# A change to a kernel

A Trainium2 kernel in Tile. Each change is traced through the code before it is run; then its result is given, and at the end why.

## The inputs

From the reference program:

~~~python
D_MODEL = 1024
BATCH = 1
SEQ = 1024
DEPTH = 1
RET_HEADS = 4
RET_DK = 256
RET_DV = 512
RET_CHUNK = 128
RET_QK_W = RET_HEADS * RET_DK
RET_V_W = RET_HEADS * RET_DV
ATT_GROUPS = ((128, 1), (512, 4), (2048, 16))
N_ATT_GROUPS = len(ATT_GROUPS)
ATT_HEADS_PER_GROUP = 4
ATT_HEAD_DIM = 128
ATT_GROUP_W = ATT_HEADS_PER_GROUP * ATT_HEAD_DIM
N_ATT_HEADS = N_ATT_GROUPS * ATT_HEADS_PER_GROUP
REL_BUCKETS = 32
REL_MAX_DIST = 2048
D_FF = 4 * D_MODEL
N_BRANCHES = 2
RMS_EPS = 1e-6
GN_EPS = 1e-5
ROPE_BASE = 10000.0
IN_SIZES = ([RET_QK_W, RET_QK_W, RET_V_W, RET_V_W]
            + [ATT_GROUP_W] * (3 * N_ATT_GROUPS)
            + [D_MODEL] * N_BRANCHES)
IN_COLS = sum(IN_SIZES)
IN_OFFSETS = [sum(IN_SIZES[:i + 1]) for i in range(len(IN_SIZES) - 1)]
kernel_name = "hybrid_retention_dilated_attn_block"
_drawn_inputs = setup_inputs
def setup_inputs(seed: int = 0) -> dict:
    key = jax.random.key(seed)
    ks = jax.random.split(key, 18)
    nrm = jax.random.normal
    f32 = jnp.float32
    return {
        "x": nrm(ks[0], (BATCH, SEQ, D_MODEL), f32),
        "c": nrm(ks[1], (BATCH, D_MODEL), f32),
        "w_ada": nrm(ks[2], (DEPTH, D_MODEL, 6 * D_MODEL), f32) * D_MODEL ** -0.5,
        "b_ada": nrm(ks[3], (DEPTH, 6 * D_MODEL), f32) * 0.02,
        "norm1_g": 1.0 + 0.02 * nrm(ks[4], (DEPTH, D_MODEL), f32),
        "w_in": nrm(ks[5], (DEPTH, D_MODEL, IN_COLS), f32) * D_MODEL ** -0.5,
        "rel_bias": nrm(ks[6], (REL_BUCKETS, N_ATT_HEADS), f32) * 0.5,
        "ret_gn_g": 1.0 + 0.02 * nrm(ks[7], (DEPTH, RET_V_W), f32),
        "ret_gn_b": 0.02 * nrm(ks[8], (DEPTH, RET_V_W), f32),
        "w_ret_out": nrm(ks[9], (DEPTH, RET_V_W, D_MODEL), f32) * RET_V_W ** -0.5,
        "w_att_out": nrm(ks[10], (DEPTH, ATT_GROUP_W, D_MODEL), f32) * ATT_GROUP_W ** -0.5,
        "w_o": nrm(ks[11], (DEPTH, D_MODEL, D_MODEL), f32) * D_MODEL ** -0.5,
        "norm2_g": 1.0 + 0.02 * nrm(ks[12], (DEPTH, D_MODEL), f32),
        "w_ff1": nrm(ks[13], (DEPTH, D_MODEL, D_FF), f32) * D_MODEL ** -0.5,
        "w_ff2": nrm(ks[14], (DEPTH, D_FF, D_MODEL), f32) * D_FF ** -0.5,
        "norm_f_g": 1.0 + 0.02 * nrm(ks[15], (D_MODEL,), f32),
    }
def setup_inputs(seed=0):
    import zlib
    import numpy as np
    out = dict(_drawn_inputs(seed))
    spreads = {}
    factors = {'norm1_g': 5.291,
     'ret_gn_g': 21.418,
     'ret_gn_b': 21.525,
     'norm2_g': 13.749,
     'norm_f_g': 21.063,
     'rel_bias': 14.762}
    for name, (base, spread) in spreads.items():
        noise = np.random.default_rng([zlib.crc32(name.encode()), seed]).standard_normal(out[name].shape)
        drawn = base * np.exp(spread * noise) if base else spread * noise
        out[name] = __import__('jax').numpy.asarray(drawn.astype(out[name].dtype))
    for name, factor in factors.items():
        out[name] = (out[name] * factor).astype(out[name].dtype)
    return out
~~~

## The kernel

This version passes the check below. Parts that the changes do not touch are left out, as marked.

~~~python
import itertools
import math
from contextlib import ExitStack
import numpy as np
import concourse.bass as bass
import concourse.tile as tile
from concourse import mybir
from concourse._compat import with_exitstack
F32 = mybir.dt.float32
F32R = mybir.dt.float32r
AF = mybir.ActivationFunctionType
ALU = mybir.AluOpType
AX = mybir.AxisListType
P = 128
# ... lines 15 to 21 left out
DFF = 4096
# ... lines 23 to 44 left out
class Steps:
# ... lines 46 to 49 left out
    def mark(self):
        self.marks.append(sum(len(loads) for loads, _, _ in self.steps))
    def add(self, body, loads=(), manual=False):
        self.steps.append((list(loads), body, manual))
    def run(self, pre):
# ... lines 55 to 70 left out
        def prepare(s, room, only=False):
# ... lines 72 to 74 left out
            while len(results[s]) < len(loads):
                prep = loads[len(results[s])][1]
                if getattr(prep, "weight", False):
# ... lines 78 to 84 left out
                results[s].append(prep(raws.pop(state["used"])))
# ... lines 86 to 99 left out
        for s, (loads, body, manual) in enumerate(self.steps):
# ... lines 101 to 103 left out
            if manual == "late":
# ... lines 105 to 111 left out
def block_kernel(ctx, tc, io, stop=None, dbg=None):
# ... lines 113 to 130 left out
    def ps_mm(name):
        return PS["p"].tile([P, 2, 512], F32, tag="mm", bufs=2, name=name)
# ... lines 133 to 149 left out
    def split_w(raw):
        hi = whl.tile([P, 1024], F32R, tag="wh", name=raw.name + "h")
        lo = whl.tile([P, 1024], F32R, tag="wl", name=raw.name + "l")
        nc.scalar.copy(hi, raw)
# ... lines 154 to 161 left out
            nc.tensor.matmul(o, wh, xl, start=False, stop=False, skip_group_check=skip)
        for o, (xh, xl) in zip(outs, xs):
            nc.tensor.matmul(o, wh, xh, start=False, stop=last, skip_group_check=skip)
    def wk(w, k):
        return w[0][:, k * P:(k + 1) * P], w[1][:, k * P:(k + 1) * P]
    ORDER = ("11", "s1", "s3", "s2", "12", "22", "s4")
    OPERAND = {"11": "11", "12": "21", "s1": "t1", "s2": "t2", "s3": "t3", "22": "t4", "s4": "22"}
    BANK = {"11": 0, "12": 0, "s1": 1, "s4": 1, "s2": 2, "s3": 3, "22": 3}
    class Blocks:
        def __init__(self, name, operands, slots, kept, place, sums, temps, out):
            self.name, self.x, self.slots, self.kept = name, operands, slots, kept
            self.place, self.sums, self.temps, self.out = place, sums, temps, out
            self.raw, self.w, self.ps, self.t, self.s = {}, {}, {}, {}, {}
            self.low = None
        def prep(self, *items):
            for q, n in items:
                b11, b12 = self.raw[q, 1][:, :512], self.raw[q, 1][:, 512:]
                b21, b22 = self.raw[q, 2][:, :512], self.raw[q, 2][:, 512:]
                if self.low and self.low[:2] == (q, {"s2": "s1", "s4": "s2"}.get(n)):
                    self.flush()
                if n[0] == "s":
                    if n == "s1":
                        self.s[q] = self.sums(f"{self.name}s{q}")
                    src = self.s[q][:, int(n == "s3")]
                    x, y = {"s1": (b21, b22), "s2": (src, b11), "s3": (b21, b11), "s4": (src, b12)}[n]
                    nc.vector.tensor_add(src, x, y)
                else:
                    src = {"11": b11, "12": b12, "22": b22}[n]
                kind = self.slots.pop(0)
                t = self.place(kind, f"{self.name}w{q}{n}")
                nc.scalar.copy(t[:, :512], src)
                self.flush()
                self.low = q, n, t, src
                self.w[q, n] = t, kind
        def flush(self):
            if self.low:
                _, _, t, src = self.low
                self.low = None
                nc.vector.tensor_sub(t[:, 512:], src, fv(t[:, :512]))
        def mm(self, q, n, ms=range(4)):
            if self.low and self.low[:2] == (q, n):
                self.flush()
            bank = BANK[n]
            ps = self.ps.setdefault(q, [None] * 4)
            if ps[bank] is None:
                ps[bank] = ps_s(f"{self.name}p{q}{bank}")
            t, kind = self.w[q, n]
            for m in ms:
                mm3([ps[bank]], (t[:, m * P:m * P + P], t[:, 512 + m * P:512 + m * P + P]), [self.x[OPERAND[n], m]],
                    m == 0 and n not in ("12", "s4", "22"), m == 3, True)
            if ms[-1] == 3 and self.kept(kind):
                self.slots.append(kind)
# ... lines 214 to 223 stand in the diff
                self.out(q, "22", v, d)
            elif n == "12":
                self.out(q, "11", a)
            elif n == "22":
                self.out(q, "21", c, u)
            elif n == "s4":
                self.out(q, "12", u, d)
        def run(self, items, sums, before=lambda q, n: None, after=lambda q, n: None, ahead=(), rate=lambda q: 9):
            items_ahead = lambda i: i + 1 < len(items) and items[i + 1][1] in ahead
            for i, (q, n) in enumerate(items):
                before(q, n)
                self.mm(q, n)
                if n in ahead:
                    self.post(q, n)
                for _ in range(min(rate(q), len(sums))):
                    if len(self.slots) < 2:
                        break
                    self.prep(sums.pop(0))
                if not items_ahead(i):
                    self.flush()
                if n not in ahead:
                    self.post(q, n)
                after(q, n)
    r0 = ExitStack()
    right0 = r0.enter_context(tc.tile_pool(name="right0", bufs=1, side="right"))
    cb = right0.tile([P, 1024], F32, name="cb")
    hpool_ctx = ExitStack()
    hpool = hpool_ctx.enter_context(tc.tile_pool(name="hpool", bufs=1))
    hh = [hpool.tile([P, S], F32R, name=f"hh{k}") for k in range(NK)]
    hl = [hpool.tile([P, S], F32R, name=f"hl{k}") for k in range(NK)]
    def halves(h, l):
        return [(h[:, :512], l[:, :512]), (h[:, 512:], l[:, 512:])]
    hx = [halves(hh[k], hl[k]) for k in range(NK)]
    decay = right0.tile([P, H * C], F32, name="decay")
    cs = right0.tile([P, 2, S], F32, name="cossin")
    x_ctx = ExitStack()
    xpool = x_ctx.enter_context(tc.tile_pool(name="xpool", bufs=1, reuse_waits="tile"))
    def x4(name, dt=F32):
        return xpool.tile([P, 1024], dt, tag="x", bufs=26, name=name)
    xt = [x4(f"xt{k}") for k in range(NK)]
    rb1 = x4("rb1")
    onehot = [x4("onehot0"), x4("onehot1")]
    rows = [x4("rows"), onehot[1][:, 384:]]
    brow_d = [dram.tile([12, 384], F32, name=f"browd{g}") for g in range(3)]
    bias_d = [[dram.tile([P, 384], F32, name=f"biasd{g}_{a}") for a in range(4)] for g in range(3)]
    early = {}
    def early_load(k):
        for i in (SC1 + k, SH1 + k):
            early[i] = x4(f"em{i}")
            nc.sync.dma_start(early[i], io["w_ada"][i])
        nc.sync.dma_start(xt[k], io["xT"][k])
# ... lines 275 to 342 left out
    def bias_rows(g):
        ps = ps_s(f"pb{g}")[:12, :384]
        nc.tensor.matmul(ps, rel[:33], bias_cut(onehot, g)[:33], start=True, stop=True)
        r = bias_cut(rows, g)[:12]
        nc.scalar.copy(r, ps)
# ... lines 348 to 357 left out
    def mod_prep(i):
        def prep(raw):
            nc.vector.scalar_tensor_tensor(raw, raw, 1.0, cb, op0=ALU.mult, op1=ALU.mult,
                                           accum_out=mods[:, i:i + 1])
            nc.vector.tensor_add(mods[:, i:i + 1], mods[:, i:i + 1], vec[:, VC_BADA + i:VC_BADA + i + 1])
        return prep
# ... lines 364 to 379 left out
    def proj_mm(ps, w, ks=range(NK)):
# ... lines 381 to 413 left out
    WN = ("11", "12", "22", "s1", "s2", "s3", "s4")
    wv_d = {n: [dram.tile([P, 1024], F32, name=f"wrv{n}{j}") for j in range(4)] for n in WN}
    ws_d = {n: [dram.tile([P, 1024], F32, name=f"wro{n}{j}") for j in range(4)] for n in WN}
    WB = {"s1": 2, "s3": 2, "11": 0, "12": 1, "22": 3}
    copies = [(d, src, n, j) for d, src in ((wv_d, "w_rv"), (ws_d, "w_ret_out"))
              for ns in (("s1", "s3"), ("11",), ("12",), ("22",)) for j in range(4) for n in ns]
    def copy_block():
        if copies:
            d, src, n, j = copies.pop(0)
            nc.sync.dma_start(d[n][j], io[src][WB[n], j])
            if n == "s3":
                quarter_sums(d, io[src], j)
    def quarter_sums(d, src, j):
        s1, s2, s3, s4 = (d[f"s{i}"][j] for i in (1, 2, 3, 4))
        def add(out, x):
            nc.gpsimd.dma_start(out, x, accum_op=ALU.add, max_dma_last_dim=8192)
        add(s1, src[3, j])
        add(s3, src[0, j])
        nc.gpsimd.dma_start(s2, s1)
        add(s2, src[0, j])
        nc.gpsimd.dma_start(s4, s2)
# ... lines 435 to 478 left out
    def jit_qk(i):
# ... lines 480 to 487 left out
        nc.scalar.copy(t[:, 0], src)
# ... lines 489 to 498 left out
    def s_kt(i):
# ... lines 500 to 503 left out
        ps = ps_s(f"sT{h}{c}")
# ... lines 505 to 519 left out
        nc.scalar.copy(sm, ps[:, :C])
        nc.vector.tensor_add(sm, sm, ps[:, C:2 * C])
        nc.vector.tensor_mul(sm, sm, decay[:, h * C:(h + 1) * C])
        nc.scalar.copy(smh, sm)
# ... lines 524 to 535 left out
    def on_T(h, c):
        po = ps_s(f"oT{h}{c}", (P, 4, P))
        on = hd["o", h, c]
        if c == 0:
            hd["on", h] = [etile(f"on{h}{e}") for e in range(4)]
        for e in range(4):
            nc.tensor.transpose(po[:, e, :], on[:, e * P:(e + 1) * P], ident)
        for e in range(4):
            nc.scalar.copy(hd["on", h][e][:, c * C:(c + 1) * C], po[:, e, :])
# ... lines 545 to 555 left out
    def chunk(h, c, ahead, w=None):
# ... lines 557 to 571 left out
        if c < NC - 1:
            kh, kl = hd["k", g]
            for i in range(2):
                kv = ps_s(f"kv{h}{c}{i}")
                mm3([kv], (kh[:, i, :], kl[:, i, :]), [(vh, vl)], True, True)
                kvs.append(kv)
# ... lines 578 to 580 left out
        for i, kv in enumerate(kvs):
            if g == 0:
                nc.scalar.copy(sh[:, i, :], kv)
# ... lines 584 to 600 left out
        for i in range(2) if g == 0 else ():
            nc.scalar.copy(st[:, i, :], kvs[i])
        if g > 0 and c < NC - 1:
            for i in range(2):
                nc.scalar.copy(sh[:, i, :], st[:, i, :])
# ... lines 606 to 619 left out
        on = p.tile([P, DV], F32, tag="on", bufs=1, name=f"onm{h}{c}")
# ... lines 621 to 633 left out
    def av_k(g, k, w):
# ... lines 635 to 648 left out
        for c in range(NC) if k == NK - 1 else ():
# ... lines 650 to 652 left out
            nc.scalar.copy(o, av[g][c])
            nc.sync.dma_start(va_d[g][c * C:(c + 1) * C], o)
    def split_first(raw):
        hi = whl.tile([P, 1024], F32R, tag="wh", name=raw.name + "h")
        lo = whl.tile([P, 1024], F32R, tag="wl", name=raw.name + "l")
        nc.scalar.copy(hi, raw)
        first["lows"].append(lambda: nc.vector.tensor_sub(lo, raw, fv(hi)))
        return hi, lo
    split_first.weight = True
    def av_first(kk):
        def body(ahead, w):
            for k in (2 * kk, 2 * kk + 1):
                if k == 0:
                    for j, rb in enumerate(first["rb"]):
                        nc.scalar.copy(rb1[:, 512 * j:512 * j + 512], rb)
# ... lines 668 to 702 left out
    def sums_of_h(name, ms=range(4)):
        low = None
        for m in ms:
# ... lines 706 to 718 left out
            else:
                r = o0
                nc.vector.scalar_tensor_tensor(r, o0, sh, o1, op0=ALU.add, op1=ALU.subtract)
            if name != "t4":
                t = x4(f"xa{name}{m}", F32R)
                XA[name, m] = t[:, :512], t[:, 512:]
            if low:
                nc.vector.tensor_sub(low[0], low[1], fv(low[2]))
            hi, lo = XA[name, m]
            nc.scalar.copy(hi, r)
            low = lo, r, hi
        nc.vector.tensor_sub(low[0], low[1], fv(low[2]))
    def av_step(g, kk):
        def body(w):
            if (g, kk) == (1, 0):
                for m in range(4):
                    nc.sync.dma_start(h12_d[m][:, 0], fv(hh[2 * m][:, 512:]))
                    nc.sync.dma_start(h12_d[m][:, 1], fv(hl[2 * m][:, 512:]))
                sh = mods[:, SH1:SH1 + NK].rearrange("p (m j) -> p m j", j=2)
                nc.vector.tensor_sub(dsh1, sh[:, :, 0], sh[:, :, 1])
            for k in (2 * kk, 2 * kk + 1):
                av_k(g, k, w)
            if g == 1 and kk < 3:
                sums_of_h(("t1", "t3", "t2")[kk])
            if (g, kk) == (1, 3):
                a_load(0, 1)
                a_load(0, 2)
            if (g, kk) == (2, 1):
                BA.prep((0, "11"), (0, "s1"))
            if (g, kk) == (2, 2):
                a_load(1, 1)
                a_load(1, 2)
                BA.prep((0, "s3"), (0, "s2"))
        return body
    r_pairs = [("r", t, h) for h in range(H) for t in "qk"]
    a_pairs = [("a", g, p) for p in range(2) for g in range(3)]
    g_pairs = [("g", i) for i in range(len(GATES) // 2)]
    PAIRS = [{"r": r_pairs, "a": a_pairs, "g": g_pairs}[i].pop(0) for i in "rargrargrargrargaa"]
    NA = len(PAIRS)
    OA = {}
    def a_load(q, part):
        pair = PAIRS[q]
        src = io[{"g": "w_gate2", "a": "w_aq"}.get(pair[0]) or f"w_r{pair[1]}"]
        i = 2 * pair[1] + pair[2] if pair[0] == "a" else pair[-1]
        if q == 0 or q % 2 == 0 and part == 2:
            r = x4(f"wa{q}{part}")
        else:
            r = wraw.tile([P, 1024], F32, tag="raw", name=f"wa{q}{part}")
        nc.sync.dma_start(r, src[2 * i + part - 1])
        BA.raw[q, part] = r
    def a_place(kind, name):
        return x4(name, F32R) if kind == "x" else whl.tile([P, 1024], F32R, tag=kind, name=name)
# ... lines 771 to 779 stand in the diff
            OA[q] = [x4(f"qa{q}{i}") for i in range(2)]
        i, t = int(n[0]) - 1, int(n[1]) - 1
        o, view = OA[q][i][:, 512 * t:512 * t + 512], lambda z: z
        if pair[0] == "a" and pair[1] == 1:
            o = OA[q][i].rearrange("p (r n i) -> p r n i", r=4, n=2)[:, :, t, :]
            view = lambda z: z.rearrange("p (i r) -> p r i", r=4)
        elif pair[0] == "a" and pair[1] == 2:
            o = OA[q][i].rearrange("p (r i) -> p r i", r=8)[:, :, 64 * t:64 * t + 64]
            view = lambda z: z.rearrange("p (i r) -> p r i", r=8)
        f = AF.Sigmoid if pair[0] == "g" else AF.Copy
        if y is None:
            nc.scalar.activation(o, view(x), f)
        else:
            (nc.vector.tensor_add if n == "12" else nc.vector.tensor_sub)(o, view(x), view(y))
            if pair[0] == "g":
                nc.scalar.activation(o, o, f)
        if n in ("12", "21"):
            if pair[0] == "g":
                dst = gate_d[GATES[2 * pair[1] + i]]
            elif pair[0] == "a":
                dst = aq_d[pair[2], pair[1], i]
            else:
                return
            nc.sync.dma_start(dst, OA[q][i])
    def rotate(q):
        _, t, h = PAIRS[q]
        u, v = BA.t[q]
        for hf in range(2):
            hs = slice(512 * hf, 512 * hf + 512)
            x1, x2, cos, sin = OA[q][0][:, hs], OA[q][1][:, hs], cs[:, 0, hs], cs[:, 1, hs]
            for f, o, x, y in ((nc.vector.tensor_mul, u, x2, sin), (nc.vector.tensor_mul, v, x1, sin),
                               (nc.vector.tensor_mul, x1, x1, cos), (nc.vector.tensor_mul, x2, x2, cos),
                               (nc.vector.tensor_sub, x1, x1, u), (nc.vector.tensor_add, x2, x2, v)):
                f(o, x, y)
                yield
        for i in range(2):
            nc.sync.dma_start(qk_d[h][:, 2 * (t == "k") + i], OA[q][i])
    gate_d = [dram.tile([P, S], F32, name=f"gated{i}") for i in range(16)]
    BA = Blocks("qa", XA, ["x"] * 4 + ["wh", "wl"] * 3, lambda kind: True, a_place, a_two, a_temps, a_out)
    def queries_keys(ahead):
        for _ in range(4):
            copy_block()
        sums = [(q, n) for q in range(NA) for n in ORDER][4:]
        def before(q, n):
            if n == ORDER[0] and q + 2 < NA:
                for part in (1, 2):
                    a_load(q + 2, part)
        turns = []
        def after(q, n):
            if q == 0 and n in ("11", "s1"):
                sums_of_h("t4", (0, 1) if n == "11" else (2, 3))
            if q == 0 and n == "22":
                gn_signs()
            if n in ("s1", "s2", "12"):
# ... lines 834 to 836 left out
            if n == ORDER[-1] and PAIRS[q][0] == "r":
                while turns:
                    drain(turns.pop())
                turns.append(rotate(q))
            if q == NA - 1 and n in ("s1", "s4"):
# ... lines 842 to 845 left out
        BA.run([(q, n) for q in range(NA) for n in ORDER], sums, before, after, ("s2",), lambda q: 1 if q == 0 else 2)
# ... lines 847 to 849 left out
    VPLAN = {"11": ("11", 1, "a"), "12": ("21", 1, "b"), "s1": ("t1", 1, "c"), "s2": ("t2", -1, "a"),
             "s3": ("t3", -1, "a"), "22": ("t4", -1, "a"), "s4": ("22", 1, "c")}
    VSEQ = [(hp, n) for hp in range(2) for n in VPLAN]
    V = {"post": []}
# ... lines 854 to 872 left out
    def v_mm(i, p):
        hp, n = VSEQ[i]
        x, _, bank = VPLAN[n]
        new = n in ("11", "12", "s1")
# ... lines 877 to 882 left out
    def v_post(i, p):
        hp, n = VSEQ[i]
        ps = V["ps", VPLAN[n][2], p]
# ... lines 886 to 888 left out
        if n in ("11", "s2"):
            nc.scalar.copy(r1, ps)
            return
        if n == "s1":
# ... lines 893 to 902 left out
        else:
            src, dst = {"12": (r1, r1), "s3": (r2, r2), "s4": (r1, r2)}[n]
            (nc.vector.tensor_sub if n == "s3" else nc.vector.tensor_add)(dst, src, ps)
            nc.scalar.copy(t[:, 0], dst)
            nc.vector.tensor_sub(t[:, 1], dst, fv(t[:, 0]))
        blk = {"12": "11", "s4": "12", "s3": "22", "22": "21"}[n]
        nc.sync.dma_start(v_d[2 * hp + int(blk[0]) - 1][:, p + 4 * (int(blk[1]) - 1)], fv(t))
    def values(ahead):
        last = len(VSEQ) - 1
        for i, (hp, n) in enumerate(VSEQ):
            if i + 2 <= last:
                v_load(i + 2)
            for p in range(4):
                v_mm(i, p)
                if V["post"]:
                    v_post(*V["post"].pop())
                V["post"].append((i, p))
# ... lines 920 to 937 left out
        v_post(*V["post"].pop())
# ... lines 939 to 1023 left out
    def q_prep(pair, g, a):
        def prep(raw):
            hi, lo = ring(f"qh{pair}{g}{a}"), ring(f"ql{pair}{g}{a}")
            nc.scalar.mul(hi, raw, QSCALE)
            nc.vector.scalar_tensor_tensor(lo, raw, QSCALE, fv(hi), op0=ALU.mult, op1=ALU.subtract)
            A["q", g, a] = (hi, lo)
        return prep
    def k_split(pair, g, a, ps):
        hi, lo = ring(f"kh{pair}{g}{a}"), ring(f"kl{pair}{g}{a}")
        src, h_, l_ = by_blocks(ps, g), shaped(hi, g), shaped(lo, g)
        nc.scalar.copy(h_, src)
        nc.vector.tensor_sub(l_, src, fv(h_))
        A["k", g, a] = (hi, lo)
    def scores_gen(pair, g, a):
# ... lines 1038 to 1041 left out
        for bank in SB[g]:
# ... lines 1043 to 1045 left out
            for blk in bank:
# ... lines 1047 to 1049 left out
                cols.append((col, n))
# ... lines 1051 to 1102 left out
    def v_split(pair, g, low=True):
        for j in range(2):
            lo = A["l", g, j]
            hi = v_tile(pair, g, j, "vh")
            nc.scalar.copy(hi, fv(lo))
# ... lines 1108 to 1172 left out
    PT = {
# ... lines 1174 to 1178 left out
    def pv_tr(pair, g, a, bank):
# ... lines 1180 to 1186 left out
        nc.scalar.copy(ph[:, :n], pt[:, :n])
        nc.vector.tensor_sub(pl[:, :n], pt[:, :n], fv(ph[:, :n]))
        return ph, pl
    def pv_mm(g, a, bank, pt, acc, seen):
        ph, pl = pt
        runs = []
        for i, (q, half, k) in enumerate(bank):
            if runs and runs[-1][2] == k and q == runs[-1][1] + runs[-1][3] and q % 4 != 0:
                runs[-1][3] += 1
            else:
                runs.append([i, q, k, 1])
# ... lines 1198 to 1207 left out
    def pv_end(pair, g, a, acc):
        f = flat(acc)
        sumt = A["P", 0, a][:, :1024]
        if g == 0:
            nc.scalar.copy(sumt, f)
        else:
            t = A["P", g, a][:, :1024]
            nc.scalar.copy(t, f)
# ... lines 1216 to 1218 left out
        if g == 2:
# ... lines 1220 to 1222 left out
            nc.scalar.copy(ah, sumt)
            nc.vector.tensor_sub(al, sumt, fv(ah))
            A["att", h] = (ah, al)
    def pv(pair, *groups):
        items = [(g, a, bank) for g in groups for a in range(2) for bank in PT[g]]
        accs = {}
        queue = []
        def mm(g, a, bank, pt):
            if (g, a) not in accs:
                accs[g, a] = (ps_mm(f"pv{pair}{g}{a}"), set())
            pv_mm(g, a, bank, pt, *accs[g, a])
            if bank is PT[g][-1]:
                pv_end(pair, g, a, accs[g, a][0])
                return True
            return False
        for item in items:
            if item[2] is PT[item[0]][0]:
                del A["scaled", item[0], item[1]]
            queue.append((*item, pv_tr(pair, *item)))
            yield item is items[2]
            if len(queue) == 3:
                yield mm(*queue.pop(0))
        for item in queue:
            yield mm(*item)
# ... lines 1247 to 1290 left out
    def cover_step(pair, n):
        i = COVER[pair][n]
        def body(*args):
# ... lines 1294 to 1319 left out
            if n < 3:
                nc.vector.tensor_copy(t[:, :512], ps[:, 0])
                nc.scalar.copy(t[:, 512:], ps[:, 1])
                raw_gates.append((i, t))
# ... lines 1324 to 1333 left out
    for pair in range(2):
        for i, (g, a) in enumerate(combos):
            steps.add(att_step(pair, i),
                      [wsplit(io["w_ak"][g * 4 + 2 * pair + a])] +
                      ([(aq_d[pair, *combos[i - 1]], q_prep(pair, *combos[i - 1]))] if i > 0 else []),
                      manual=("late" if pair else True) if i == 0 else False)
        for n in range(len(COVER[pair])):
            more = [(aq_d[pair, *combos[-1]], q_prep(pair, *combos[-1]))] if n == 0 else []
            steps.add(cover_step(pair, n), more + [wsplit(io["w_gate"][len(COVER[0]) * pair + n])], manual={2: True, 3: "late"}.get(n, False))
    G = {}
    gate_ctx = ExitStack()
    mh_ctx = ExitStack()
    def gate_step(ahead, w):
        while sums_left:
            result_sum()
        ps = ps_mm("gate9")
# ... lines 1350 to 1353 left out
        G["p"] = gate_ctx.enter_context(tc.tile_pool(name="gates", bufs=1, side="right", reuse_waits="tile"))
        t = G["p"].tile([P, S], F32, tag="g1", bufs=8, name="g11")
        nc.scalar.activation(t, flat(ps), AF.Sigmoid)
        G[1, 1] = t
# ... lines 1358 to 1361 left out
        G[b, j] = G["p"].tile([P, S], F32, tag=f"g{b}", bufs=8, name=f"g{b}{j}")
        nc.sync.dma_start(G[b, j], gate_d[8 * b + j])
    steps.add(gate_step, [wsplit(io["w_gate"][len(COVER[0] + COVER[1])])], manual="late")
    def open_mh():
        hpool_ctx.close()
        G["mh"] = mh_ctx.enter_context(tc.tile_pool(name="mh", bufs=1, reuse_waits="tile"))
        nc.vector.scalar_tensor_tensor(a2, mods[:, SC2:SC2 + NK], 1.0, vec[:, VC_N2:VC_N2 + NK],
                                       op0=ALU.add, op1=ALU.mult)
        G["mp"] = mh_ctx.enter_context(tc.tile_pool(name="mp", bufs=1, reuse_waits="tile"))
# ... lines 1371 to 1374 left out
    def k4_mm(ps, w, f, xs, ks=range(4)):
# ... lines 1376 to 1401 left out
    RPLAN = {"11": ("11", -1, "a"), "s1": ("t1", 1, "c"), "s2": ("t2", 1, "a"), "s4": ("22", 1, "c"),
             "s3": ("t3", -1, "a"), "12": ("21", 1, "b"), "22": ("t4", -1, "a")}
    RSEQ = [(n, c) for n in RPLAN for c in range(2)]
    Q = {"ps": {}, "post": [], "last": [], "todo": []}
# ... lines 1406 to 1419 left out
    def r_low(*now):
        Q["last"].append(now)
# ... lines 1422 to 1447 left out
    def r_w(i, s):
        lo, hi = Q["w", i, s], r_place(i, "h", s)
        nc.scalar.copy(hi, fv(lo))
        r_low(lo, hi, 1.0)
        Q["w", i, s] = hi, lo
    def r_mm(i, p):
        n, c = RSEQ[i]
        bank = RPLAN[n][2]
        new = n in ("11", "s1", "12") and c == 0
# ... lines 1457 to 1462 left out
    def r_post(n, p):
        ps = Q["ps", RPLAN[n][2], p]
        if n == "11":
            Q["r", 2 * p] = G["p"].tile([P, S], F32, tag="g0", bufs=8, name=f"ret{2 * p}")
        if n == "s1":
# ... lines 1468 to 1471 left out
        dst = {"11": e[:, :512], "12": e[:, :512], "s2": e[:, 512:], "s4": e[:, 512:]}.get(n)
        if n[0] == "s" and n in ("s1", "s3"):
            dst = o[:, 512:]
        if n in ("11", "s1", "s2"):
            nc.scalar.copy(dst, ps)
        else:
            (nc.vector.tensor_add if n == "12" else nc.vector.tensor_sub)(dst, dst, ps)
    def r_gate_load(blk):
        for j in range(2):
            t = G["mp"].tile([P, 2, 512], F32, tag="rl", bufs=2, name=f"ga{blk}{j}")
# ... lines 1482 to 1490 left out
            nc.vector.scalar_tensor_tensor(ga, Q["ps", "a", p], -1.0, ga, op0=ALU.mult, op1=ALU.mult)
# ... lines 1492 to 1496 left out
    def r_split(blk, p):
# ... lines 1498 to 1504 left out
        nc.scalar.copy(hi, m)
        nc.vector.tensor_sub(lo, m, fv(hi))
        G["m", i, hf] = hi, lo
    DONE = {"s4": "12", "s3": "22", "12": "11"}
    def ret_out(ahead):
        banks(True)
        for p in range(4):
            Q["ps", "c", p] = ps_s(f"roc{p}")
        for i, (n, c) in enumerate(RSEQ):
            if i + 2 < len(RSEQ):
                r_w_load(i + 2)
            if i + 3 < len(RSEQ):
                r_x_load(i + 3)
            blk = {6: "12", 9: "22", 11: "11", 13: "21"}.get(i)
            if blk:
                r_gate_load(blk)
            for p in range(4):
                r_mm(i, p)
                if Q["post"]:
                    r_post(*Q["post"].pop())
                if c == 1:
                    Q["post"].append((n, p))
                if p < 2 and i + 1 < len(RSEQ):
                    r_w(i + 1, p)
                elif p > 1 and i + 2 < len(RSEQ):
                    r_x(i + 2, p - 2)
                if p == 3 or i >= len(RSEQ) - 2:
                    r_flush()
                if c == 0 and i > 0 and RSEQ[i - 1][0] in DONE:
                    r_final(DONE[RSEQ[i - 1][0]], p)
                if i == len(RSEQ) - 1:
                    if p < 2:
                        r_split("11", 2 * p)
                        r_split("11", 2 * p + 1)
                    if p > 0:
                        r_final("21", p - 1)
                    if p == 1:
                        ahead(1)
            if i == len(RSEQ) - 2:
                for f in (1, 3, 5, 7):
                    x1_load(f)
        for f in (0, 2, 4, 6):
            x1_load(f)
        r_final("21", 3)
    for j in range(4):
        steps.add(att_out_step(j), [wsplit(io["w_att_out"][j])])
    steps.add(ret_out, manual=True)
    def x1_load(f, src=None):
        t = G["p"].tile([P, S], F32, tag="g0", bufs=8, name=f"x1{'r' if src else ''}_{f}")
        nc.sync.dma_start(t, (src or io["xT"])[f])
        G["x1", f] = t
    def norm_acc(x, f, key, pool):
        n = x.shape[1]
        if f == 0:
            acc = pool.tile([P, 512], F32, tag="nacc", bufs=2, name=f"acc{key}")[:, :n]
# ... lines 1560 to 1566 stand in the diff
        def body(w):
            if hf == 0 and f < 4:
                r_split("12", f)
                r_split("22", f)
            if hf == 0 and 0 < f < 5:
                w1_load((f - 1) % 2, 1 + (f - 1) // 2)
            if (hf, f) in EARLY:
                BF.prep(*EARLY[hf, f])
            if hf == 1 and f in (5, 6):
                w1_load(2, f - 4)
            hs = slice(512 * hf, 512 * hf + 512)
            ps = ps_s(f"wo{hf}{f}")
            ks = (0, 2, 4, 6, 1, 3, 5, 7)
            for k in ks:
                mm3([ps], wk(w, k), [G["m", k, hf]], k == 0, k == 7)
            if hf == 1 and f == 0:
                G["rs"] = rstd_rows(G["acc", "n20"], "n20", G["mp"])
            if hf == 1 and f == 1:
                G["rb"] = rstd_bcast(G["rs"], 0, 4, "n20")
            if hf == 1 and 1 < f < 7:
                h2_first(((0, 1), (2,), (3, 4), (5,), (6, 7))[f - 2])
            x = G["x1", f][:, hs]
            nc.vector.scalar_tensor_tensor(x, ps, mods[:, G1 + f:G1 + f + 1], x, op0=ALU.mult, op1=ALU.add)
            nc.sync.dma_start(x1_d[f][:, hs], x)
            norm_acc(x, f, f"n2{hf}", G["mp"])
        return body
    x1_d = [dram.tile([P, S], F32, name=f"x1d{f}") for f in range(8)]
    X = {}
    EARLY = {(0, 4): ((0, "11"), (1, "11")), (0, 5): ((0, "12"), (1, "12")), (0, 6): ((0, "s1"), (0, "s3")),
             (0, 7): ((1, "s1"), (1, "s3")), (1, 0): ((0, "s2"), (0, "s4")), (1, 1): ((1, "s2"), (1, "s4")),
             (1, 6): ((0, "22"),), (1, 7): ((1, "22"),)}
    def h2_first(ks):
        def low():
            k, t, lo, hi = G.pop("h2low")
            nc.vector.scalar_tensor_tensor(lo, t, mods[:, SH2 + k:SH2 + k + 1], fv(hi), op0=ALU.add, op1=ALU.subtract)
        for k in ks:
            t = G["x1", k][:, :512]
            nc.vector.scalar_tensor_tensor(t, t, a2[:, k:k + 1], G["rb"], op0=ALU.mult, op1=ALU.mult)
            hi, lo = mh(f"h2h{k}"), mh(f"h2l{k}")
            nc.scalar.activation(hi, t, AF.Identity, bias=mods[:, SH2 + k:SH2 + k + 1])
            X[("11", "21")[k % 2], k // 2] = (hi, lo)
            if "h2low" in G:
                low()
            G["h2low"] = (k, t, lo, hi)
        if ks[-1] == NK - 1:
            low()
    for hf in range(2):
        for f in range(8):
            steps.add(wo_step(hf, f), [wsplit(io["w_o"][f])])
    steps.mark()
    M = {}
    NQ = DFF // 256
    NS = 3
    a_d = {t: dram.tile([P, S], F32, name=f"ad{t}") for t in range(8 * NS, 2 * NQ)}
    xs_d = [dram.tile([P, 7, 4, 512], F32, name=f"xsd{c}") for c in range(NS)]
    def w1_load(q, part):
        if q < 2:
            t = G["p"].tile([P, 1024], F32, tag="g1", bufs=8, name=f"w1r{q}{part}")
        elif q < 3:
            t = wraw.tile([P, 1024], F32, tag="raw", name=f"w1r{q}{part}")
        else:
            t = G["p"].tile([P, 1024], F32, tag="g0", bufs=8, name=f"w1r{q}{part}")
        nc.sync.dma_start(t, io["w_ff1"][2 * q + part - 1])
        BF.raw[q, part] = t
    def f_place(kind, name):
        if kind[:3] == "att":
            return A["r1"].tile([P, 1024], F32R, tag="att", bufs=8, name=name)
        if kind == "g1":
            return G["p"].tile([P, 1024], F32R, tag="g1", bufs=8, name=name)
# ... lines 1636 to 1643 stand in the diff
        i, t = int(n[0]) - 1, int(n[1]) - 1
        o = M["out", q][i][:, 512 * t:512 * t + 512]
        if y is None:
            nc.scalar.activation(o, x, AF.Relu)
        else:
            (nc.vector.tensor_add if n == "12" else nc.vector.tensor_sub)(o, x, y)
            nc.scalar.activation(o, o, AF.Relu)
        nc.scalar.activation(o, o, AF.Square)
        if n in ("12", "21"):
            r = M["out", q][i]
            if q >= 4 * NS:
                nc.sync.dma_start(a_d[2 * q + i], r)
            elif i == 0:
                nc.sync.dma_start(xs_d[q // 4][:, 0, q % 4], r[:, :512])
            else:
                nc.sync.dma_start(xs_d[q // 4][:, 1:3, q % 4], r.rearrange("p (t x) -> p t x", t=2))
    def a_sums(q, part):
        e, o = M["out", q]
        r = A["r1"].tile([P, 2, 512], F32, tag="att", bufs=8, name=f"as{q}{part}")
        if part == 0:
            nc.vector.tensor_sub(r[:, 0], e[:, :512], e[:, 512:])
            nc.vector.scalar_tensor_tensor(r[:, 1], r[:, 0], -1.0, o[:, 512:], op0=ALU.mult, op1=ALU.subtract)
            M["t2", q] = r[:, 1]
        else:
            nc.vector.tensor_sub(r[:, 0], o[:, 512:], e[:, 512:])
            nc.vector.scalar_tensor_tensor(r[:, 1], M.pop(("t2", q)), -1.0, o[:, :512], op0=ALU.mult,
                                           op1=ALU.subtract)
        nc.sync.dma_start(xs_d[q // 4][:, 3 + 2 * part:5 + 2 * part, q % 4], r)
    BF = Blocks("f", X, ["g1"] * 4 + ["att*"] * 4 + ["att"] * 2 + ["att*"] * 2 + ["wh", "wl"] * 3,
                lambda kind: kind in ("att", "wh", "wl"), f_place, f_sums, f_temps, f_out)
    def x_split(name, m, src, pool, tag, bufs, k=None):
        if tag == "mh":
            hi, lo = mh(f"x{name}{m}h"), mh(f"x{name}{m}l")
        else:
            t = pool.tile([P, 1024], F32R, tag=tag, bufs=bufs, name=f"x{name}{m}")
            hi, lo = t[:, :512], t[:, 512:]
        X[name, m] = hi, lo
        if k is None:
            nc.scalar.copy(hi, src)
            return lambda: nc.vector.tensor_sub(lo, src, fv(hi))
        sh = mods[:, SH2 + k:SH2 + k + 1]
        nc.scalar.activation(hi, src, AF.Identity, bias=sh)
        return lambda: nc.vector.scalar_tensor_tensor(lo, src, sh, fv(hi), op0=ALU.add, op1=ALU.subtract)
    def ff1(ahead):
        def t_(k, half):
            return G["x1", k][:, 512 * half:512 * half + 512]
        def norm(k):
            t = t_(k, 1)
            nc.vector.scalar_tensor_tensor(t, t, a2[:, k:k + 1], G["rb"], op0=ALU.mult, op1=ALU.mult)
        BF.mm(0, "11", range(3))
        G["rs"] = rstd_rows(G["acc", "n21"], "n21", G["mp"], lambda: BF.prep((2, "11"), (2, "s1")))
        BF.mm(0, "11", range(3, 4))
        BF.post(0, "11")
        BF.mm(1, "11", range(2))
# ... lines 1698 to 1705 stand in the diff
            norm(2 * m)
            t1 = t_(2 * m, 0)
            nc.vector.tensor_sub(t1, t1, t_(2 * m, 1))
            if low:
                low()
# ... lines 1711 to 1718 stand in the diff
                norm(2 * m + 1)
            lows.append(x_split("22", m, t_(2 * m + 1, 1), None, "mh", 32, 2 * m + 1))
            t3 = t_(2 * m, 1)
            nc.vector.scalar_tensor_tensor(t3, t3, dsh[:, m:m + 1], t_(2 * m + 1, 1), op0=ALU.add, op1=ALU.subtract)
            if m > 0:
                low()
            low = x_split("t3", m, t3, G["p"], "g1", 8)
        def t2(m):
            k = 2 * m + 1
            t = t_(k, 1)
            lows[m]()
            nc.vector.scalar_tensor_tensor(t, t, mods[:, SH2 + k:SH2 + k + 1], t_(2 * m, 0), op0=ALU.add, op1=ALU.add)
            return x_split("t2", m, t, G["p"], "g1", 8)
        for m in range(4):
            l = t2(m)
            low()
            low = l
            if m == 0:
                BF.mm(0, "s3")
                BF.mm(1, "s3")
        low()
        BF.mm(0, "s2")
        BF.mm(1, "s2")
        def t4(m):
            k = 2 * m + 1
            t = t_(k, 0)
            nc.vector.scalar_tensor_tensor(t, t, mods[:, SH2 + k:SH2 + k + 1], t_(k, 1), op0=ALU.add, op1=ALU.subtract)
            return x_split("t4", m, t, A["r1"], "att", 8)
        low = t4(0)
        BF.post(0, "s2")
        low()
        low = t4(1)
        BF.post(1, "s2")
        low()
        low = t4(2)
        l = t4(3)
        low()
        l()
        for k in range(NK):
            del G["x1", k]
        for q in (3, 4):
            for part in (1, 2):
# ... lines 1761 to 1767 stand in the diff
                for part in (1, 2):
                    w1_load(q + 2, part)
# ... lines 1770 to 1785 stand in the diff
        b_x(1, 1)
    PLAN = {"11": (0, "a", "11", 1), "s1": (3, "c", "22", -1), "s2": (4, "a", "12", 1), "s4": (2, "c", "12", 1),
            "s3": (5, "a", "22", -1), "12": (1, "b", "11", 1), "22": (6, "a", "21", -1)}
    SEQ = [(c, n) for c in range(NS) for n in PLAN]
    RAWS = [dict(zip(("11", "21", "22", "12"), t)) for t in
            (("raw raw", "raw rl", "rl wh", "wl wh"), ("wl wl", "wh raw", "raw raw", "rl rl"),
             ("wh wh", "wl wl", "wl wh", "rl rl"))]
    B = {"low": [], "ps": {}, "post": []}
    def b_tiles(name):
        return (G["p"].tile([P, S], F32R, tag="g1", bufs=8, name=name + "h"),
                A["r1"].tile([P, S], F32R, tag="att", bufs=8, name=name + "l"))
    def b_raw(c, b, s):
        tag = RAWS[c][b].split()[s]
        pool = {"raw": wraw, "rl": G["mp"]}.get(tag, whl)
        t = pool.tile([P, 1024], F32, tag=tag, bufs=2 if tag == "rl" else 3, name=f"w2r{c}{b}{s}")
        nc.sync.dma_start(t, io["w_ff2s"][(4 * c + ("11", "12", "21", "22").index(b)) * 2 + s])
        B[c, b, s] = t
    def b_flush():
        if B["low"]:
            lo, src, hi = B["low"].pop()
            nc.vector.tensor_sub(lo, src, fv(hi))
    def b_split(hi, lo, src):
        nc.scalar.copy(hi, src)
        b_flush()
        B["low"].append((lo, src, hi))
    def b_load(i):
        for j in range(2):
            if i < len(SEQ):
                c, n = SEQ[i]
                src = xs_d[c][:, PLAN[n][0], 2 * j:2 * j + 2].rearrange("p m x -> p (m x)")
            else:
                src = a_d[8 * NS + 2 * (i - len(SEQ)) + j]
            lo = A["r1"].tile([P, S], F32R, tag="att", bufs=8, name=f"b{i}{j}l")
            nc.sync.dma_start(fv(lo), src)
            B["x", i, j] = lo
    def b_x(i, j):
        lo = B["x", i, j]
        hi = G["p"].tile([P, S], F32R, tag="g1", bufs=8, name=f"b{i}{j}h")
        b_split(hi, lo, fv(lo))
        if i < len(SEQ):
            B["x", i, j] = [(hi[:, 512 * m:512 * m + 512], lo[:, 512 * m:512 * m + 512]) for m in range(2)]
        else:
            M["a", 8 * NS + 2 * (i - len(SEQ)) + j] = hi, lo
    def b_w(i, p):
        c, n = SEQ[i]
        b11, b12, b21, b22 = (B[c, b, p // 2][:, 512 * (p % 2):512 * (p % 2) + 512] if (c, b, p // 2) in B else None
                              for b in ("11", "12", "21", "22"))
        if n == "s1":
            B["s", p] = G["mh"].tile([P, 512], F32, tag="mh", bufs=32, name=f"w2s{c}{p}")
        if n == "s3":
            src = b21
            nc.vector.tensor_add(src, b21, b11)
        elif n[0] == "s":
            src = B["s", p]
            nc.vector.tensor_add(src, *{"s1": (b21, b22), "s2": (src, b11), "s4": (src, b12)}[n])
# ... lines 1841 to 1845 left out
    def b_mm(i, p):
        c, n = SEQ[i]
        bank = PLAN[n][1]
        if n in ("11", "s1", "12"):
            B["ps", bank, p] = ps_s(f"f2{bank}{i}{p}")
        ps, (wh, wl) = B["ps", bank, p], B["w", i, p]
        for m in range(4):
            mm3([ps], (wh[:, m * P:m * P + P], wl[:, m * P:m * P + P]), [B["x", i, m // 2][m % 2]],
                m == 0 and n in ("11", "s1", "12"), m == 3, True)
# ... lines 1855 to 1859 left out
        nc.vector.scalar_tensor_tensor(x, B["ps", bank, p], g, x, op0=ALU.mult, op1=ALU.add)
    def second_ahead(n):
# ... lines 1862 to 1865 left out
        elif n == "s1":
# ... lines 1867 to 1870 left out
        elif n == "s3":
# ... lines 1872 to 1879 left out
    def ff2_blocks(ahead):
        for i, (c, n) in enumerate(SEQ):
# ... lines 1882 to 1887 left out
            if c + 1 < NS:
                for b in {"s3": ("11", "21"), "12": ("12",), "22": ("22",)}.get(n, ()):
# ... lines 1890 to 1893 left out
            for p in range(4):
# ... lines 1895 to 1899 left out
                if B["post"]:
                    b_post(*B["post"].pop())
                B["post"].append((i, p))
# ... lines 1903 to 1906 left out
        b_post(*B["post"].pop())
    def a_prep(t):
        def prep(raw):
            hi, lo = b_tiles(f"a{t}")
            nc.scalar.copy(hi, raw)
            nc.vector.tensor_sub(lo, raw, fv(hi))
            M["a", t] = (hi, lo)
        return prep
# ... lines 1915 to 1927 left out
    def last_prep(j):
        def prep(raw):
            for f in range(2):
                src = raw[:, 512 * f:512 * f + 512]
                hi, lo = mh(f"wlh{j}{f}"), mh(f"wll{j}{f}")
                nc.scalar.copy(hi, src)
                nc.vector.tensor_sub(lo, src, fv(hi))
                WL[2 * j + f] = (hi, lo)
        return prep
    def ff2_last(r, j):
        t0, n = RUNS[r]
        hs = slice(t0, t0 + n)
        def body():
            for i in (2 * j, 2 * j + 1):
# ... lines 1942 to 1947 left out
                norm_acc(x, i, f"nf{r}", G["mp"])
# ... lines 1949 to 1965 left out
    def fin_rows(r):
        G["rs", r] = rstd_rows(G["acc", f"nf{r}"], f"nf{r}", G["mp"])
# ... lines 1968 to 1980 left out
    def staging(r, i):
        n = RUNS[r][1]
        if n == 512:
            t = G["mp"].tile([P, 1024], F32, tag="rl", bufs=2, name=f"out{r}{i}")
# ... lines 1985 to 1999 left out
    steps.run(startup)
# ... lines 2001 to 2070 left out
    gates = lambda js: np.concatenate([w[:, 10752 + P * j:10752 + P * j + P] for j in js], axis=1)
# ... lines 2072 to 2098 left out
def kernel(**inputs):
# ... lines 2100 to 2104 left out
    for name, a in packed.items():
# ... lines 2106 to 2113 left out
~~~

## The check

Each version is built for the chip and then run in the instruction-level simulator with its race detector on. The run must end, and the outputs must be finite and agree with the reference within bounds. A version can fail by a data race, a semaphore race, a deadlock, NaN or inf, wrong values, a read of memory that it has not written, or a refusal by the build. The simulator fills memory that was never written with NaN and refuses most reads of bytes that still belong to an earlier tile. Tile gives a tile its slot at its first write; tiles of one tag take their slots in the order in which the code first writes them, while other ready work may be reordered; a deadlock over slots is found when the kernel is built.

## Change 1, to the kernel above

~~~diff
--- before.py
+++ after.py
@@ -214,10 +214,12 @@
         def post(self, q, n):
             a, d, b, c = self.ps[q]
             if n == "11":
-                self.t[q] = self.temps(f"{self.name}t{q}")
+                self.t[q] = [self.temps(f"{self.name}t{q}", 0)]
                 nc.scalar.copy(self.t[q][0], a)
                 return
-            u, v = self.t[q]
+            if n == "s2":
+                self.t[q].append(self.temps(f"{self.name}t{q}", 1))
+            u, v = self.t[q][0], self.t[q][-1]
             if n == "s2":
                 nc.vector.tensor_sub(u, u, b)
                 nc.vector.tensor_sub(v, c, u)
@@ -771,9 +773,11 @@
     def a_two(name):
         t = x4(name)
         return t.rearrange("p (a b) -> p a b", a=2)
-    def a_temps(name):
-        t = a_two(name)
-        return t[:, 0], t[:, 1]
+    pairs = {}
+    def a_temps(name, i):
+        if i == 0:
+            pairs[name] = a_two(name)
+        return pairs[name][:, i]
     def a_out(q, n, x, y=None):
         pair = PAIRS[q]
         if q not in OA:
@@ -1560,7 +1564,7 @@
             nc.scalar.activation(acc, x, AF.Square)
             G["acc", key] = acc
         else:
-            sq = pool.tile([P, 512], F32, tag="nsq", bufs=2, name=f"sq{key}{f}")[:, :n]
+            sq = pool.tile([P, 512], F32, tag="nsq", bufs=3, name=f"sq{key}{f}")[:, :n]
             nc.scalar.activation(sq, x, AF.Square)
             (nc.vector if f == 7 else nc.gpsimd).tensor_add(G["acc", key], G["acc", key], sq)
     def wo_step(hf, f):
@@ -1636,8 +1640,9 @@
         return whl.tile([P, 1024], F32R, tag=kind, name=name)
     def f_sums(name):
         return G["mp"].tile([P, 2, 512], F32, tag="rl", bufs=2, name=name)
-    def f_temps(name):
-        return [G["mp"].tile([P, 512], F32, tag=t, bufs=2, name=name + t) for t in ("nsq", "h2t")]
+    def f_temps(name, i):
+        t = ("nsq", "h2t")[i]
+        return G["mp"].tile([P, 512], F32, tag=t, bufs=3 - i, name=name + t)
     def f_out(q, n, x, y=None):
         if ("out", q) not in M:
             M["out", q] = [G["p"].tile([P, S], F32, tag="g0", bufs=8, name=f"a{2 * q + i}") for i in range(2)]
@@ -1698,8 +1703,11 @@
         G["rb"] = rstd_bcast(G["rs"], 0, 4, "n21")
         BF.mm(1, "11", range(2, 4))
         BF.post(1, "11")
-        BF.prep((2, "s3"))
+        BF.prep((2, "s3"), (2, "12"))
         BF.mm(0, "12")
+        t = G["mp"].tile([P, 512], F32, tag="f11", name="f11")
+        nc.scalar.copy(t, BF.ps[0][0])
+        BF.ps[0][0] = t
         BF.mm(1, "12")
         low = None
         for m in range(4):
@@ -1711,8 +1719,11 @@
             low = x_split("t1", m, t1, None, "mh", 32)
         norm(1)
         low()
+        BF.mm(2, "11")
+        BF.post(2, "11")
         BF.mm(0, "s1")
         BF.mm(1, "s1")
+        BF.mm(2, "12")
         lows = []
         for m in range(4):
             if m > 0:
@@ -1761,7 +1772,7 @@
                 w1_load(q, part)
         for q in range(2):
             BF.post(q, "12")
-        sums = [(q, n) for q in range(2, NQ) for n in ORDER]
+        sums = [(q, n) for q in range(2, NQ) for n in ORDER if (q, n) not in ((2, "11"), (2, "12"))]
         items = [(q, n) for n in ("s4", "22") for q in range(2)] + sums
         def before(q, n):
             if q > 2 and n == ORDER[0] and q + 2 < NQ:
@@ -1770,16 +1781,18 @@
             if q == NQ - 1 and n in ("s2", "12"):
                 for f in range(3):
                     x1_load(f + 3 * (n == "12"), x1_d)
-        late = {(0, "22"): (0, 0), (2, "11"): (0, 1), (2, "12"): (1, 0), (2, "22"): (1, 1)}
+        late = {(0, "22"): (0, 0), (2, "s1"): (0, 1), (2, "s2"): (1, 0), (2, "22"): (1, 1)}
         late.update({(q + 1, n): (q, part) for q in range(2, 4 * NS) for part, n in enumerate(("11", "s1"))})
         def after(q, n):
             if (q, n) in late:
                 a_sums(*late[q, n])
+            if (q, n) == (2, "s3"):
+                BF.post(2, "12")
             if q == NQ - 2 and n in ("12", "22"):
                 b_raw(0, "11", int(n == "22"))
             if q == NQ - 1:
                 second_ahead(n)
-        BF.run(items, sums[3:], before, after, ("s2",))
+        BF.run(items, sums[2:], before, after, ("s2",))
         x1_load(6, x1_d)
         x1_load(7, x1_d)
         b_x(1, 0)
~~~

### Trace

1. The hunks, in order.
- `Blocks.post`: `self.temps` now takes an index. u is created at "11" and v at "s2", and `self.t[q]` becomes a list.
- `a_temps(name, i)`: one x4 tile per name, held in the new dict `pairs`.
- `norm_acc`: tag "nsq" goes from 2 to 3 bufs, 2 KiB per partition more.
- `f_temps(name, i)`: "nsq" with 3 bufs, "h2t" with 2.
- `ff1` first part: an extra `prep` of (2,"12"), and a new tag "f11" (2 KiB) that takes q0's bank 0.
- `ff1` second part: `mm`/`post` of (2,"11") before s1, and `mm(2,"12")` after s1.
- `sums`, `late`, `after`, `sums[2:]`: bookkeeping for the moved items.

2. Does any `post` read a v that does not exist yet? `u, v = self.t[q][0], self.t[q][-1]` gives v = u before "s2". The uses of v are `nc.vector.tensor_sub(v, c, u)` and `self.out(q, "22", v, d)`, in the "s2" branch after the append. Posts for "s1" and "s3" match no printed branch. `post(2,"12")` runs before s2 and calls only `self.out(q, "11", a)`. `rotate` unpacks `u, v = BA.t[q]` after "s4", when the list has two entries. Closed.

3. For BA, `pairs[name] = a_two(name)` is made at i=0, and `pairs[name][:, i]` gives the same halves as before. Names are `qat{q}`, unique per q. The halves are written by the copy at "11" (u) and the subtract at "s2" (v) before any read. Closed.

4. Tag "nsq": the live u tiles are ft0, ft1 and ft2, since `BF.post(2, "11")` now comes before q0 and q1 finish. That is three, with three bufs. The sq tiles of `norm_acc` in `wo_step` come earlier, and each is consumed by its add. ft3, at (3,"11"), needs ft0, whose last use is `self.out(q, "21", c, u)` at (0,"22") or the "s4" read; both precede it. Both printed users pass bufs=3 (`3 - i` with i=0). "h2t": each v is written and read within one "s2" post, so two bufs serve q0, q1, q2. Closed.

5. Weight slots in `Blocks("f", ...)`: the list holds 4+4+2+2+6 = 18 entries. EARLY takes 14: the four g1, the eight att kinds, then wh for (0,"22") and wl for (1,"22"). Then (2,"11") takes wh, (2,"s1") wl, (2,"s3") wh, and the new (2,"12") wl, number 18. The pop never meets an empty list. wh and wl each have three tiles live, the number of entries the list gives them.

6. Returns: `mm(2,"11")` appends wh, `mm(2,"12")` wl, `mm(0,"s2")` att. After item (0,"s4") the list is wh, wl, att, att. The loop stops below 2, so it preps (2,"s2") in wh, (2,"22") in wl and (2,"s4") in att. The wh and wl slots come from tiles whose matmuls are already issued. If the slot were instead that of (0,"22"), that matmul waits on nothing behind the new copy: its bank 3 read is in `post(0,"s2")`, earlier. Eight slots stay in circulation, so seven items are prepared ahead as before.

7. Is any prep doubled or lost? `sums` without (2,"11") and (2,"12") begins s1, s3, s2, 22, s4. `sums[2:]` begins at (2,"s2"), and s1, s3 and 12 of q2 are already prepped. Each appears once. The low half of (2,"12") stays pending in `self.low`. `mm(2,"12")` meets `self.low[:2] == (q, n)` and flushes first, so `t[:, 512:]` is written before the matmul reads it. The source `raw[2, 1]` was loaded by `w1_load(2, f - 4)` at f=5. Closed.

8. PSUM. Live after the s2 matmuls formerly: q0 banks 0-3 and q1 banks 0-3, eight. Now `nc.scalar.copy(t, BF.ps[0][0])` is the last access of q0's bank 0, and `BF.ps[0][0] = t` redirects later reads. Live: q1 bank 0, q2 bank 0, and banks 1, 2, 3 of both q0 and q1, again eight. If `G["rb"]` sits in PSUM, at s1 there are q1 0, q2 0, rb and two bank-1 tiles, five, as before. Its last reader, `norm`, comes before s3 is issued. (2,"s1") later gets a bank after the posts of "s2" and "12" have released theirs. No cycle.

9. Accumulation in bank 0 of q2: "11" starts at m=0, and `post(2,"11")` copies a to u before `mm(2,"12")` accumulates with no start. Tile orders the copy between them as read then write. In the Trainium skill's PSUM page a matmul without the first flag adds where the bits are set, and nothing else writes that tile. For q0 the copy to f11 follows both `mm(0,"11")` and `mm(0,"12")`, so f11 holds the full sum. `mm(0, ...)` never touches bank 0 again, because the remaining s1, s3, s2, s4 and 22 map to 1, 3, 2, 1, 3. `post(0,"12")` reads f11 through `nc.scalar.activation(o, x, AF.Relu)`, a legal SBUF operand.

10. Operands of q2's early products: "11" reads X["11", m] and "12" reads X["21", m]. Both are built in `h2_first` for all k, with the last `low()` at k=7, on first-half tokens. They are the same X tiles that q0 and q1 use. Closed.

11. Tag "g0" at `post(2,"12")`: out0 2, out1 2, w1r3 2, w1r4 2, total eight. M["out",2] needs out0's slots. out0's last readers are `a_sums(0, 1)` and its stores, now after (2,"s1"), before `BF.post(2, "12")` after (2,"s3"). Had `late` kept (2,"11") as a key, that entry would never fire; the changed key fires. The odd tile of out2 is first written by `post(2,"s2")` and takes out0's second slot. w1r5, loaded before (3,"11"), finds out1's free, freed by `a_sums(1, 1)` after (2,"22"). Closed.

12. `a_sums` data: (0,0) after (0,"22") needs out 11, 12, 22 of q0, from posts "12", "s4", "s2", all earlier. (0,1) after (2,"s1") needs out 21 from (0,"22"). (1,0) after (2,"s2") needs q1's 11, 12, 22, and (1,1) its 21 from (1,"22"). All are written. Tag "att": four t4, two kept weight slots, two sum tiles, eight. as10 takes as00's slot after as01 has read M["t2", 0]. For q2, out 11 is written before "s4" triggers the store of e. Closed.

13. Space: growth is 2 KiB for nsq and 2 KiB for f11. The other tiles' totals are in left-out lines, so no sum can be formed. `t` in `ff1` shadows no printed name used there.

14. Weighing: no printed line gives a race, an unwritten read, a slot cycle or a wrong product. The riskiest new access is `post(2,"12")` writing out2 in a full "g0" tag, closed by the `late` key `(2, "s1"): (0, 1)`. What remains open is the 4 KiB of space. The forecast is a pass.

Verdict before the run: it passes the check (chance of passing: 83 in 100).

### Result

The version passed the check. It also gave the right result on a Trainium2 chip.

## Why change 1 passed

A near version deadlocked:

~~~text
DeadlockException: Deadlock detected!
Tile a4_13348 (needed by I-13350, InstActivation from kernel.py::1652) is waiting for a slot of tag 'g0' of pool 'gates' (bufs=8); all of that tag's slots are held by a0_13310, a1_13311, a2_13322, a3_13323, w1r31_13336, w1r32_13338, w1r41_13340, w1r42_13342.
If the tiles on a line above must be live at the same time, raise bufs= for their tag or give some of them another tag.
  line 2120, in kernel: with tile.TileContext(nc) as tc:
~~~

From that version to this one:

~~~diff
--- before.py
+++ after.py
@@ -1771,5 +1771,5 @@
             for part in (1, 2):
                 w1_load(q, part)
-        for q in range(3):
+        for q in range(2):
             BF.post(q, "12")
         sums = [(q, n) for q in range(2, NQ) for n in ORDER if (q, n) not in ((2, "11"), (2, "12"))]
@@ -1787,4 +1787,6 @@
             if (q, n) in late:
                 a_sums(*late[q, n])
+            if (q, n) == (2, "s3"):
+                BF.post(2, "12")
             if q == NQ - 2 and n in ("12", "22"):
                 b_raw(0, "11", int(n == "22"))
~~~

The easiest place to break is tag "g0" with 8 slots. When the new early result of q=2 is posted, out tiles a0 to a3 and raws w1r31, w1r32, w1r41 and w1r42 hold all eight. The near version ran `for q in range(3): BF.post(q, "12")` directly after loading those raws. `f_out` then makes a4 and writes it with an activation, and the message names a4 as waiting on exactly those eight holders.

None of them can be finished there in code order. a0 and a1 are still written by the posts of (0,"s4") and (0,"22") and read by `a_sums(0, 0)` and `a_sums(0, 1)`, all later. The raws wait for preps of q=3 and q=4. That reordering could not get past the waiting activation is likely; the message gives only slots.

The passing version stops at `range(2)` and posts in `after` at `(q, n) == (2, "s3")`. The key `(2, "s1"): (0, 1)` has by then issued the last reads of a0 and a1, so a4 and later a5 get their slots. w1r5 comes at (3,"11"), after `a_sums(1, 1)` has ended the use of a2 and a3.

The rule, that a first write needs a slot whose earlier tile has ended its accesses, comes from the message and the check.

The trace in hindsight. The forecast was right, and step 11 decided it: the same eight holders, and a release before the post of (2,"12"). The near version's message confirms its count. Steps 2, 5, 7, 9 and 12 recount correctly: 18 list entries with 14 taken early, `sums[2:]` starting at (2,"s2"), and eight "att" tiles. Step 5 (slots behind "wh" and "wl") and step 8 (slots behind `ps_s`) rested on left-out declarations, and step 13 could form no sum. The passing run settles those doubts for the build; the chip gave the right result too.

To carry over. When a post that first writes a tile of a full tag is moved earlier, list the holders of every slot at that point and check that the last access of one of them is already earlier in the code.
